# A change to a kernel

A Trainium2 kernel in raw Bass. Each change is traced through the code before it is run; then its result is given, and at the end why.

## The inputs

From the reference program:

~~~python
D_MODEL = 1024
BATCH = 1
SEQ = 256
DEPTH = 1
CTX_LEN = 256
GRID_W = 64
N_MIXERS = 2
EPS = 1e-6
N_MOD = 6
HG_EXPAND = 128
HG_HEADS = D_MODEL // HG_EXPAND
HG_DV = D_MODEL // HG_HEADS
HG_CHUNK = 64
N_HG_PROJ = 5
POOL_WINDOWS = (2, 4, 8, 16)
POOL_GROUPS = len(POOL_WINDOWS)
POOL_GDIM = D_MODEL // POOL_GROUPS
N_EXPERTS = 16
N_EXPERT_GROUPS = 4
EXPERTS_PER_GROUP = N_EXPERTS // N_EXPERT_GROUPS
TOP_K = 2
D_EXPERT = 256
DEPTH_2 = 4
CHUNK = 64
N_MIXERS_2 = 3
N_RET = (DEPTH_2 + 2) // 3
N_CONV = (DEPTH_2 + 1) // 3
N_SB = DEPTH_2 // 3
RET_HEADS = 4
RET_DK = D_MODEL // RET_HEADS
RET_DV = 2 * D_MODEL // RET_HEADS
ROPE_BASE = 10000.0
CONV_WIDTH = 31
SB_HEADS = 16
SB_DH = D_MODEL // SB_HEADS
SB_BLOCK = 128
D_FF = 4 * D_MODEL
_drawn_inputs = setup_inputs
def setup_inputs(seed=0):
    out = dict(first_inputs(seed))
    for name, value in second_inputs(seed + 1).items():
        if name != "x":
            out[name + "_2"] = value
    return out
def setup_inputs(seed=0):
    import zlib
    import numpy as np
    out = dict(_drawn_inputs(seed))
    spreads = {}
    factors = {'ctx': 3.501,
     'c_ctx': 4.236,
     'hg_lb_fwd': 2.786,
     'hg_lb_bwd': 2.729,
     'ret_q_norm_2': 3.88,
     'ret_k_norm_2': 3.925,
     'ret_gn_w_2': 4.004,
     'ret_gn_b_2': 7.964,
     'conv_pw1_b_2': 8.0,
     'conv_dw_b_2': 5.817,
     'conv_ln_w_2': 5.491,
     'conv_ln_b_2': 8.0,
     'conv_pw2_b_2': 7.091,
     'sb_q_norm_2': 8.0,
     'sb_k_norm_2': 26.847,
     'final_norm_2': 8.208}
    for name, (base, spread) in spreads.items():
        noise = np.random.default_rng([zlib.crc32(name.encode()), seed]).standard_normal(out[name].shape)
        drawn = base * np.exp(spread * noise) if base else spread * noise
        out[name] = __import__('jax').numpy.asarray(drawn.astype(out[name].dtype))
    for name, factor in factors.items():
        out[name] = (out[name] * factor).astype(out[name].dtype)
    return out
~~~

## The kernel

This version passes the check below. Parts that the changes do not touch are left out, as marked.

~~~python
from contextlib import ExitStack
import concourse.bass as bass
from concourse import mybir
F32 = mybir.dt.float32
F32R = mybir.dt.float32r
I32 = mybir.dt.int32
ALU = mybir.AluOpType
ACT = mybir.ActivationFunctionType
AX = mybir.AxisListType.X
MUL, ADD, SUB = ALU.mult, ALU.add, ALU.subtract
D = 1024
EPS = 1e-6
# ... lines 13 to 40 left out
    def at(self, *event):
        return self.sem, self.table[event] if self.counted else 1
    def last(self):
        return self.sem, self.n
# ... lines 45 to 50 left out
    def all(self, n):
        return self.sem, 16 * n
# ... lines 53 to 56 left out
    def hold(self, pe, bank, *use):
        for name, value in self.freed.get(self.now.get(bank), ()):
            pe.wait_ge(self.signals[name].sem, value)
        self.now[bank] = use
        self.place[use] = bank
        return bank
# ... lines 63 to 66 left out
    def of(self, *use):
        return self.place.get(use, 0)
    def free(self, use, *signals):
        self.freed[use] = [(s.name, s.n) for s in signals]
# ... lines 71 to 159 left out
def build(nc, I, out, table):
    with ExitStack() as ctx:
        sem = lambda n: ctx.enter_context(nc.semaphore(n))
        sb = lambda n, s, d=F32: ctx.enter_context(nc.sbuf_tensor(n, s, d))
# ... lines 164 to 168 left out
        prj, trn, mm = signal("pe_project"), signal("pe_transpose"), signal("pe_product")
        whi_, ahi, aps, act = signal("act_weight_hi"), signal("act_hi"), signal("act_evacuate"), signal("act_other")
        wlv, vlo, vps, xr, vec = (signal("dve_weight_lo"), signal("dve_lo"), signal("dve_evacuate"),
                                  signal("dve_residual"), signal("dve_other"))
        plo, pmod = signal("pool_lo"), signal("pool_modulation")
        s_mod = [sem(f"mod{i}_landed") for i in range(4)]
        s_ld = [sem(f"raw{i}_landed") for i in range(NR + 2)]
        first, rows, xin, consts = (Landed(sem(n)) for n in ("first_landed", "rows_landed", "x_landed", "consts_landed"))
        gateb, router, fgl = (Landed(sem(n)) for n in ("gate_landed", "router_landed", "final_g_landed"))
# ... lines 178 to 180 left out
        banks = Banks(signals, table.setdefault("place", {}), table.setdefault("freed", {}))
        bank = [ctx.enter_context(nc.psum_tensor(f"bank{i}", [128, 512], F32)) for i in range(8)]
        X = [sb(f"X{i}", [128, D])[:, :] for i in range(2)]
# ... lines 184 to 188 left out
        CST = sb("CST", [128, C_END])
        PRM = sb("PRM", [128, 540])
        SM = sb("SM", [128, 256])
        CS = sb("CS", [128, 32], F32R)
        ARENA = sb("ARENA", [128, 14848])
        RBC = sb("RBC", [128, 256])
        MR = sb("MR", [4, 512])
        GI = sb("GI", [1, 8], I32)
        G1B, G2B = sb("G1B", [128, D]), sb("G2B", [128, D])
        ar = lambda o, n: ARENA[:, o:o + n]
        ident, ones, blk = CST[:, 0:128], CST[:, 128:256], CST[:, 256:384]
        f32 = lambda ap: ap.bitcast(F32)
        two = lambda ap: ap.rearrange("p (m n) -> p m n", m=2)
# ... lines 202 to 226 left out
        col, pt, at = {}, [], 0
# ... lines 228 to 238 left out
        HX, HC = [h[:, :, 0:256] for h in H16], [h[:, :, 256:512] for h in H16]
        Y8 = [eight(h[:, :]) for h in (YH, YL)]
        eps = SM[:, 0:1]
        RW, RB, LT = ar(12544, 128), ar(12672, 16), SM[:, 176:192]
        XN = [ar(1024 * i, 1024) for i in range(2)]
        TMPA = [XN[1][:, 512 * i:512 * i + 512] for i in range(2)]
        FT, FTC = eight(ar(2048, 2048)), eight(ar(8192, 2048))
        ST = SM[:, 160:176]
        cs = SM[:, 2:18].rearrange("p (v k) -> p k v", v=2)
        CSv = CS[:, :].rearrange("p (k v) -> p k v", v=4)
        MODT = SM[:, 80:144].rearrange("p (v t) -> p v t", t=16)
# ... lines 250 to 252 left out
        MS = SM[:, 224:256]
        sh1 = MODT[:, 0, :].rearrange("p (t v) -> p v t", v=2)
        sh2 = MODT[:, 2, :].rearrange("p (t v) -> p v t", v=2)[:, 0, :]
# ... lines 256 to 265 left out
        kd2 = two(ar(13824, 512))
        DEC = SM[:, 144:160]
        HSQ, HSG = ar(9216, 512), ar(9728, 512)
        MRAW = [ar(o, 2048) for o in (10240, 6144, 8192, 12288)]
        MACC = [ar(14336, 512), G2B[:, 0:512]]
# ... lines 271 to 278 stand in the diff
        IOTA, UT, GROW = ar(8576, 640), ar(9216, 128), ar(9344, 8)
        FG = ar(11520, 1024)
        z = lambda k, n: ar(9472 + k, n)
        sg, sel, rk, wts = z(0, 32), z(32, 32), z(64, 32), z(96, 32)
        cc1, cc2 = z(128, 128), z(256, 128)
# ... lines 284 to 290 stand in the diff
        def y_of(b, h):
            if h == 0:
                return YB0
            return [t[:, 2048 + 512 * (b % 4):2560 + 512 * (b % 4)] for t in (HH, HL)]
        TG = [two(ar(9472 + 1024 * i, 512)) for i in range(2)]
        TU = [two(ar(9472 + 1024 * i + 512, 512)) for i in range(2)]
# ... lines 297 to 305 left out
        EQ, RK = SM[:, 240:248].rearrange("p (h i) -> p h i", i=2), SM[:, 248:256].rearrange("p (h i) -> p h i", i=2)
# ... lines 307 to 322 left out
        GQK = SM[:, 222:223]
# ... lines 324 to 353 left out
        def sync_program(sp):
            state, moe = {}, base["moe"]
# ... lines 356 to 369 left out
            def load_mod(n):
                c, half = 4 + n // 2, n % 2
# ... lines 372 to 403 left out
            sp.dma_start(G1B[:, :], bm[0:1, 2048:3072].to_broadcast([128, 1024])).then_inc(*gateb())
            sp.dma_start(LT, I["consts"][:, C_LT:C_LT + 16]).then_inc(*router())
            for i in range(13, len(items)):
# ... lines 407 to 413 left out
                if i == moe + 15:
                    sp.wait_ge(*mm.at("mod_late", 11, 1))
                    sp.dma_start(FG, I["final_g"].rearrange("(o n) -> o n", o=1).to_broadcast([128, 1024])).then_inc(
                        *fgl())
                if i == moe + NR + 2:
                    sp.wait_ge(*xr.at("x", "hg", 0))
                    sp.dma_start(RW, I["router_w"].rearrange("(k p) e -> p k e", p=128)).then_inc(*router())
                    sp.dma_start(RB, I["router_b"].rearrange("(o e) -> o e", o=1).to_broadcast([128, 16])).then_inc(
                        *router())
                    sp.dma_start(G2B[:, :], bm[0:1, 5120:6144].to_broadcast([128, 1024])).then_inc(*gateb())
                    sp.dma_start(ar(8576, 776), I["consts"][:, C_MOE:C_MOE + 776]).then_inc(*router())
# ... lines 425 to 428 left out
                if i == base["conv"] + NR + 2:
                    quiet(BEFORE["conv"])
                    sp.dma_start(BO, I["conv_pw2_b_2"].to_broadcast([128, 1024])).then_inc(*convc())
# ... lines 432 to 436 left out
            sp.dma_start(FN, I["final_norm_2"].rearrange("(o n) -> o n", o=1).to_broadcast([128, 1024])).then_inc(*finl())
            for i in range(2):
                sp.wait_ge(*vec.at("final", i))
# ... lines 440 to 446 stand in the diff
                nk = items[i][1]
                if i in whole:
                    pe.wait_ge(s_ld[place[i]], 16 * had[i])
                    return i, [raw[place[i]][:, :].rearrange("p (k n) -> p k n", k=nk)]
                pe.wait_ge(*wlow(i))
                return i, [w[turn_of[i] % NS][:, :].rearrange("p (k n) -> p k n", k=nk) for w in (whi, wlo)]
# ... lines 453 to 503 left out
            def norm(stage, xs, before=None, late=False):
# ... lines 505 to 517 left out
            def mod_rows(c):
                b = banks.next(pe, SIDE, "mod_rows", c)
                if c == 0:
                    pe.wait_ge(*vec.at("cs"))
                for half in range(2):
                    i, (w,) = take()
                    for k in range(4):
                        x = pe.matmul(bank[b][0:4, :], f32(CSv[:, 4 * half + k, :]), w[:, k, :], start=half == 0 and k == 0,
                                      stop=half == 1 and k == 3)
                    x.then_inc(*prj("item", i))
                prj.also("mod_rows", c)
# ... lines 529 to 620 left out
            def hgrn():
# ... lines 622 to 658 left out
                pe.wait_ge(*consts.all(1))
# ... lines 660 to 676 left out
                for j in range(4):
                    pe.wait_ge(*vlo.at("hg_y", j))
                    proj_a("hg", Y8, 2 * j, j == 0, j == 3)
                    if j == 0:
                        sums(3, 4)
# ... lines 682 to 697 stand in the diff
                    rows4 = (MR[:, :], G1B[0:4, 0:512])[c - 10]
                    pe.matmul(bank[3][:, :], CST[0:4, C_SEL:C_SEL + 128], rows4, start=True, stop=True).then_inc(
                        *trn("mod_cols", c))
                def gathered(b, piece, bk):
                    banks.hold(pe, bk, "gather", b, piece)
# ... lines 703 to 719 stand in the diff
                        banks.hold(pe, ps, "hidden", n)
                        if n % 4 == 0:
# ... lines 722 to 730 left out
                def turn(n):
                    bk = 1 if n < 19 else 6
# ... lines 733 to 736 left out
                    x.then_inc(*trn("moe_turn", n))
# ... lines 738 to 755 left out
                def scatter(b, h):
                    y = y_of(b, h)
                    pe.wait_ge(*ahi.at("moe_y", b, h))
                    if b == 0 and h == 0:
                        pe.wait_ge(*aps.at("places", 2))
                    for part in range(2):
                        if part:
                            pe.wait_ge(*vlo.at("moe_y", b, h))
                        for m in range(2):
                            q = 2 * m + h
                            if b == 0 and part == 0:
                                banks.hold(pe, q, "acc", "moe", q)
                            x = pe.matmul(bank[q][:, :], PT[b][:, 128 * m:128 * m + 128], y[part], start=b == 0 and part == 0,
                                          stop=b == 4 and part == 1)
                            if b == 4 and part == 1:
# ... lines 771 to 797 stand in the diff
                pe.matmul(bank[3][:, 0:4], UT, g[0], start=True, stop=True)
                pe.matmul(bank[3][:, 4:8], ones, g[0], start=True, stop=False)
# ... lines 800 to 817 stand in the diff
                        hidden(n, 0)
                    if n:
# ... lines 820 to 826 left out
                        down(n - 1)
                    if n % 4 in (1, 2) and b < 4:
# ... lines 829 to 834 stand in the diff
                        scatter(b - 1, 0)
                scatter(4, 0)
                scatter(4, 1)
            def ffn(i):
                st = ("ffn", i)
                norm(st, X, BEFORE[st], late=True)
# ... lines 841 to 849 left out
            def ret(i):
                st = ("ret", i)
                norm(st, X, BEFORE[st], late=True)
                def squares(h8):
                    b = banks.next(pe, RING, "squares", i, h8)
                    pe.wait_ge(*aps.at("square", st, h8))
# ... lines 856 to 1040 left out
        def scalar_program(ac):
# ... lines 1042 to 1050 left out
            def take(count=1):
                for _ in range(count):
                    i = state["next"]
                    state["next"] += 1
                    for n in due[i]:
                        split(n)
            def square_half(x, n, stage=None):
                ac.wait_ge(*act.last())
                ac.activation(XN[0][:, 0:512], x, ACT.Square, accum_out=ST[:, n:n + 1]).then_inc(*act("x2", stage, n))
# ... lines 1060 to 1062 left out
            def rstd(stage):
                ac.wait_ge(*vec.at("mean2", stage))
                ac.activation(ST[:, 12:14], ST[:, 10:12], ACT.Sqrt, bias=eps, scale=1.0 / D).then_inc(*act("rms", stage))
# ... lines 1066 to 1071 left out
            def add_out(stage):
                for q in (0, 2, 1, 3):
                    ac.wait_ge(*xr.at("x", stage, q))
                    m, h = q // 2, q % 2
                    square_half(X[m][:, 512 * h:512 * h + 512], q, stage)
# ... lines 1077 to 1114 left out
            def hgrn():
# ... lines 1116 to 1176 left out
                def high(p):
                    s = slice(2 * p, 2 * p + 2)
                    ac.wait_ge(*vec.at("hg_y", p))
                    ac.copy(Y8[0][:, s, :], QO[:, s, :]).then_inc(*ahi("hg_y", p))
                for u in range(8):
                    p = READ_OUT.get(u)
                    ac.wait_ge(*trn.at("kdt", u, 0))
                    b = banks.of("kdt", u, 0)
                    ac.copy(KDT[:, 0, :, :], bank[b][:, :]).then_inc(*aps("kdt", u))
# ... lines 1186 to 1188 left out
                    if p is not None:
                        ac.wait_ge(*mm.at("state", u))
# ... lines 1191 to 1195 left out
                    if p is not None:
# ... lines 1197 to 1199 left out
                        high(p)
                take()
                squares(3)
                silu_gate(3)
                take()
# ... lines 1205 to 1216 stand in the diff
                    ac.wait_ge(*mm.at("gather", b, piece))
                    if b:
                        ac.wait_ge(*vlo.at("h", b - 1, piece))
                    for k in range(4 * piece, 4 * piece + 4):
                        o = 128 * (k % 4)
                        ac.activation(FTB[:, 128 * k:128 * k + 128], bank[bk][:, o:o + 128], ACT.Identity,
                                      scale=MS[:, 16 + k:17 + k], bias=sh2[:, k:k + 1]).then_inc(*act("ftb", b, piece))
                    banks.free(("gather", b, piece), act)
                def high(b, piece):
                    ac.wait_ge(*(vec if b == 0 and piece else act).at("ftb", b, piece))
                    o = 512 * piece
                    ac.copy(HT[b % 2][0][:, 4 * piece:4 * piece + 4, :], FTB[:, o:o + 512]).then_inc(*ahi("h", b, piece))
                def outputs(b, h):
                    ac.wait_ge(*prj.at("moe_y", b, h))
                    if b and h == 0:
                        ac.wait_ge(*mm.at("scatter", b - 1, 0))
# ... lines 1233 to 1276 stand in the diff
                        bk = banks.of("moe_turn", n - 1)
                        ac.wait_ge(*trn.at("moe_turn", n - 1))
# ... lines 1279 to 1290 stand in the diff
                outputs(4, 1)
                add_out("moe")
                rstd("first")
                for h in range(2):
                    for i in range(2):
                        ac.wait_ge(*xr.at("x", "first", 2 * i + h))
                        square_half(X[i][:, 512 * h:512 * h + 512], 2 * i + h, "first")
# ... lines 1298 to 1312 left out
            def ret(i):
                st = ("ret", i)
                norm(st, H8, late=True)
                for h8 in range(8):
# ... lines 1317 to 1324 left out
                    for m in range(2):
                        ac.activation(QG[h8 % 2][:, m, :], bank[b][:, 256 * m:256 * m + 256], ACT.Identity,
                                      scale=prm(gain, 2 * i + m)).then_inc(*aps("gained", st, h8))
                    if h8 >= 2:
                        ac.wait_ge(*mm.at("squares", i, h8 - 2))
                    ac.activation(SQ2[h8 % 2], bank[b][:, :], ACT.Square).then_inc(*aps("square", st, h8))
                    banks.free(("b", (st, "qk", h8), 0), aps)
                for c in range(2):
# ... lines 1333 to 1336 left out
                    for q in (1, 3):
                        m, h = q // 2, q % 2
                        ac.wait_ge(*prj.at("acc", (st, "v", c), q))
                        ac.activation(VV[:, m, 1024 * c + 512 * h:1024 * c + 512 * h + 512], bank[q][:, :], ACT.Identity,
                                      scale=ST[:, 8 + m:9 + m]).then_inc(*aps("v", st, c, q))
# ... lines 1342 to 1346 left out
                for h in range(5):
                    if h < 4:
# ... lines 1349 to 1352 left out
                        for m in range(2):
                            ac.activation(SM[:, 218 + m:219 + m], SM[:, 215 + 2 * m:216 + 2 * m], ACT.Sqrt,
                                          bias=EQ[:, h, m:m + 1]).then_inc(*act("stats", st, h))
# ... lines 1356 to 1358 left out
                    if h < 4:
                        for jj in range(2):
# ... lines 1361 to 1364 left out
                            for m in range(2):
                                f = 4 * h + 2 * jj + m
                                ac.activation(YT[:, 2 * jj + m, :], bank[b][:, 256 * m:256 * m + 256], ACT.Identity,
                                              scale=prm("ret_gn_w_2", 16 * i + f),
                                              bias=prm("ret_gn_b_2", 16 * i + f)).then_inc(*aps("turn", st, h, jj))
# ... lines 1370 to 1379 left out
            def conv():
# ... lines 1381 to 1388 left out
                for j in range(4):
# ... lines 1390 to 1394 left out
                    for m in range(2):
                        ac.activation(CG[:, m, :], bank[b][:, 256 * m:256 * m + 256], ACT.Sigmoid,
                                      bias=prm("conv_pw1_b_2", 8 + 2 * j + m)).then_inc(*aps("conv_g", j))
# ... lines 1398 to 1442 left out
                    ac.activation(SQ3[n % 2], bank[b][:, :], ACT.Square).then_inc(*aps("square", "sb", n))
# ... lines 1444 to 1468 left out
                def high(q):
                    b = banks.of("sb_y", q)
                    ac.wait_ge(*mm.at("sb_y", 4 * q + 3))
                    ac.copy(Y8[0][:, 2 * q:2 * q + 2, :], bank[b][:, :]).then_inc(*ahi("sb_y", q))
# ... lines 1473 to 1506 left out
        def vector_program(ve):
# ... lines 1508 to 1514 left out
            def take(count=1):
                for _ in range(count):
                    i = state["next"]
                    state["next"] += 1
                    for n in due[i]:
                        split(n)
            def own(ins):
                ins.then_inc(*vec())
                ve.wait_ge(*vec.last())
# ... lines 1524 to 1529 left out
            def rstd(stage, before, at=0):
                ve.wait_ge(*act.at("x2", before, at + 3))
                p = ST[:, at:at + 4].rearrange("p (i h) -> p i h", h=2)
                ve.tensor_tensor(ST[:, 10:12], p[:, :, 0], p[:, :, 1], ADD).then_inc(*vec("mean2", stage))
                ve.wait_ge(*act.at("rms", stage))
                ve.reciprocal(ST[:, 8:10], ST[:, 12:14]).then_inc(*vec("rstd", stage))
# ... lines 1536 to 1564 left out
                            x.then_inc(*vps("ft", stage, q))
# ... lines 1566 to 1574 left out
            def add_out(stage, gate=None, bias=None):
                for q in (0, 2, 1, 3):
                    ve.wait_ge(*prj.at("acc", stage, q))
                    m, h = q // 2, q % 2
                    x = X[m][:, 512 * h:512 * h + 512]
                    g = slice(512 * h, 512 * h + 512)
                    if gate is not None:
                        ve.tensor_tensor(TMPA[m], bank[q][:, :], gate[:, g], MUL).then_inc(*vps())
                        banks.free(("acc", stage, q), vps)
                        ve.wait_ge(*vps.last())
                        ve.tensor_tensor(x, x, TMPA[m], ADD).then_inc(*xr("x", stage, q))
                    elif bias is not None:
                        ve.tensor_tensor(x, x, bank[q][:, :], ADD).then_inc(*vps())
                        banks.free(("acc", stage, q), vps)
                        ve.wait_ge(*vps.last())
                        ve.tensor_tensor(x, x, bias[:, g], ADD).then_inc(*xr("x", stage, q))
                    else:
                        ve.tensor_tensor(x, x, bank[q][:, :], ADD).then_inc(*xr("x", stage, q))
                        banks.free(("acc", stage, q), xr)
# ... lines 1594 to 1684 left out
            def hgrn():
# ... lines 1686 to 1697 left out
                def modulated(v, q):
                    stage, ft = (("hg_x", FT), ("hg_c", FTC))[v]
                    for k in (2 * q, 2 * q + 1):
                        ve.tensor_scalar(ft[:, k, :], ft[:, k, :], MS[:, 8 * v + k:8 * v + k + 1], sh1[:, v, k:k + 1], MUL,
                                         ADD).then_inc(*vec("ft", stage, q))
                def low_part(v, q):
                    stage, ft, dst = (("hg_x", FT, HX), ("hg_c", FTC, HC))[v]
# ... lines 1705 to 1772 left out
                def scales(p):
                    ve.wait_ge(*act.at("hg_scales", p))
                    ve.reciprocal(HRS, HRS).then_inc(*vec("hg_scales", p))
                def scaled(p):
# ... lines 1777 to 1779 left out
                    ve.tensor_tensor(QO[:, y, :], QO[:, y, :], two(bank[b][:, :]), MUL).then_inc(*vec("hg_y", p))
# ... lines 1781 to 1807 left out
                take()
                mean(3)
# ... lines 1810 to 1816 stand in the diff
            def rank(dst, v, n, tie, c1, c2):
                g = v.shape[1]
                vi = v.rearrange("p g (i j) -> p g i j", j=1).to_broadcast([128, g, n, n])
                vj = v.rearrange("p g (i j) -> p g i j", i=1).to_broadcast([128, g, n, n])
                tt = tie.rearrange("p (g i j) -> p g i j", g=1, i=n).to_broadcast([128, g, n, n])
# ... lines 1822 to 1826 left out
            def moe():
                def low(b, piece):
                    o = 512 * piece
                    hh, hl = HT[b % 2]
                    ve.wait_ge(*ahi.at("h", b, piece))
                    ve.tensor_tensor(hl[:, 4 * piece:4 * piece + 4, :], FTB[:, o:o + 512].rearrange("p (k n) -> p k n", k=4),
                                     f32(hh[:, 4 * piece:4 * piece + 4, :]), SUB).then_inc(*vlo("h", b, piece))
                def outputs(b, h):
                    y = y_of(b, h)
# ... lines 1836 to 1860 stand in the diff
                own(ve.tensor_scalar(rk, rk, 1.5, None, ALU.is_lt))
                own(ve.tensor_tensor(sel, sel, rk, MUL))
                own(ve.tensor_reduce(gs, quads(sel), AX, ADD))
                rank(quads(gr), quads(gs), 4, LT, c1[:, 0:2], c2[:, 0:2])
                own(ve.tensor_scalar(gr, gr, 0.5, None, ALU.is_lt))
# ... lines 1866 to 1869 left out
                own(ve.tensor_reduce(base_, quads(gx), AX, ADD))
                own(ve.tensor_scalar(away, base_, -1.0, 384.0, MUL, ADD))
                ve.wait_ge(*mm.at("counts"))
                own(ve.tensor_tensor(cnt, bank[3][:, 0:8], gr, MUL))
                own(ve.tensor_reduce(rank_, quads(cnt), AX, ADD))
                own(ve.tensor_scalar(over, rank_, 127.5, None, ALU.is_ge))
# ... lines 1876 to 1893 stand in the diff
                    ve.tensor_scalar(FTB[:, 128 * k:128 * k + 128], bank[5][:, o:o + 128], MS[:, 16 + k:17 + k],
                                     sh2[:, k:k + 1], MUL, ADD).then_inc(*vec("ftb", 0, 1))
# ... lines 1896 to 1917 stand in the diff
                        take()
                    if n:
                        bk = banks.of("moe_turn", n - 1)
                        ah, al = AT_[(n - 1) % 2]
                        ve.wait_ge(*ahi.at("moe_at", n - 1))
# ... lines 1923 to 1928 stand in the diff
                        ve.wait_ge(*prj.at("hidden", n, 1))
                        if n >= 2:
                            ve.wait_ge(*trn.at("moe_turn", n - 2))
# ... lines 1932 to 1937 stand in the diff
                outputs(4, 1)
                ve.wait_ge(*fgl.all(1))
                add_out("moe", gate=G2B)
                rstd("first", "moe")
                ve.wait_ge(*vec.last())
                for h in range(2):
                    for i in range(2):
                        x = X[i][:, 512 * h:512 * h + 512]
                        ve.scalar_tensor_tensor(x, x, ST[:, 8 + i:9 + i], FG[:, 512 * h:512 * h + 512], MUL, MUL).then_inc(
                            *xr("x", "first", 2 * i + h))
            def ffn(i):
                st = ("ffn", i)
                norm(st, prm("norm_ffn_2", 8 * i, 8), None, H8, BEFORE[st], late=True, ft_free=BEFORE_NORM[st])
                for j in range(16):
# ... lines 1952 to 1957 left out
                    ve.scalar_tensor_tensor(tr, two(bank[b][:, :]), 0.0, rbc2, ALU.max, MUL).then_inc(*vps(st, j))
                    banks.free(("b", (st, j), 0), vps)
                    ve.wait_ge(*vps.last())
# ... lines 1961 to 1967 left out
            def ret(i):
                st = ("ret", i)
                norm(st, prm("norm_mix_2", 24 * i, 8), None, H8, BEFORE[st], late=True, ft_free=BEFORE_NORM[st])
                ve.wait_ge(*retc[i].all(1))
# ... lines 1972 to 2169 left out
                def low(q):
                    b = banks.of("sb_y", q)
                    ve.wait_ge(*ahi.at("sb_y", q))
                    y = slice(2 * q, 2 * q + 2)
                    ve.tensor_tensor(Y8[1][:, y, :], two(bank[b][:, :]), f32(Y8[0][:, y, :]), SUB).then_inc(*vlo("sb_y", q))
                    banks.free(("sb_y", q), vlo)
# ... lines 2176 to 2228 left out
            def own(ins):
                ins.then_inc(*pmod())
                po.wait_ge(*pmod.last())
# ... lines 2232 to 2312 left out
~~~

## The check

Each version is built for the chip and then run in the instruction-level simulator with its race detector on. The run must end, and the outputs must be finite and agree with the reference within bounds. A version can fail by a data race, a semaphore race, a deadlock, NaN or inf, wrong values, a read of memory that it has not written, or a refusal by the build. The simulator fills memory that was never written with NaN and refuses most reads of bytes that still belong to an earlier tile.

## Change 1, to the kernel above

~~~diff
--- before.py
+++ after.py
@@ -271,8 +271,10 @@
         raw += [ar(12688, 2048), ar(5632, 2048)]
         MLATE = [ar(o, 2048) for o in (4352, 6400, 10240, 12688)]
         HRS = SM[:, 50:54]
-        PL = [ar(4352 + 640 * i, 640) for i in range(2)]
+        PL = [ar(640 * i, 640) for i in range(2)]
+        PG = [ar(4352 + 640 * i, 640) for i in range(2)]
         PT = [YH[:, 1024 + 256 * b:1280 + 256 * b] for b in range(4)] + [YL[:, 1024:1280]]
+        PLACES = ((4,), (0, 1), (2, 3))
         FTB = ar(2048, 1024)
         HT = [[eight(h[:, 1024 * i:1024 * i + 1024]) for h in (HH, HL)] for i in range(2)]
         YB0 = [t[:, 512:1024] for t in (YH, YL)]
@@ -284,7 +286,7 @@
         gs, gr, gx, cnt, cwt, tot = z(384, 8), z(392, 8), z(400, 8), z(408, 8), z(416, 8), z(424, 4)
         den, rank_, over, spot, base_, away = (z(432 + 2 * k, 2) for k in range(6))
         CW = SM[:, 18:38]
-        rw = RW.rearrange("p (k e) -> p k e", k=8)
+        rw, rws = (t.rearrange("p (k e) -> p k e", k=8) for t in (RW, z(448, 128)))
         AG = [ar(9472 + 512 * i, 256) for i in range(2)]
         AU = [ar(9472 + 512 * i + 256, 256) for i in range(2)]
         AT_ = [[t[:, 256 * i:256 * i + 256].rearrange("p (k n) -> p k n", k=2) for t in (YH, YL)] for i in range(2)]
@@ -440,7 +442,7 @@
                 sp.dma_start(out[0, 128 * i:128 * i + 128, :], XN[i]).then_inc(s_out, 16)
             sp.wait_ge(s_out, 32)
         def tensor_program(pe):
-            state = {"next": 0}
+            state = {"next": 0, "late": 0}
             def take():
                 i = state["next"]
                 state["next"] += 1
@@ -682,16 +684,19 @@
                     if j == 1:
                         spread(3, 5)
             def moe():
-                def mod_late(c, half):
-                    if half == 0:
-                        banks.hold(pe, 7, "mod_rows", c)
-                    t = 2 * (c - 10) + half
-                    pe.wait_ge(s_mod[t], 64)
-                    w = MLATE[t].rearrange("p (k n) -> p k n", k=4)
-                    for k in range(4):
-                        x = pe.matmul(bank[7][0:4, :], f32(CSv[:, 4 * half + k, :]), w[:, k, :], start=half == 0 and k == 0,
-                                      stop=half == 1 and k == 3)
-                    x.then_inc(*mm("mod_late", c, half))
+                def mod_late(count):
+                    for n in range(state["late"], state["late"] + count):
+                        c, k = 10 + n // 8, n % 8
+                        bk = (0, 2)[c - 10]
+                        if k == 0:
+                            banks.hold(pe, bk, "mod_rows", c)
+                        if k % 4 == 0:
+                            pe.wait_ge(s_mod[n // 4], 64)
+                        w = MLATE[n // 4][:, 512 * (n % 4):512 * (n % 4) + 512]
+                        x = pe.matmul(bank[bk][0:4, :], f32(CSv[:, k, :]), w, start=k == 0, stop=k == 7)
+                        if n % 4 == 3:
+                            x.then_inc(*mm("mod_late", c, k // 4))
+                    state["late"] += count
                 def mod_spread(c):
                     banks.hold(pe, 3, "mod_cols", c)
                     pe.wait_ge(*act.at("mod_rows", c))
@@ -703,17 +708,25 @@
                     for k in range(4 * piece, 4 * piece + 4):
                         c = slice(128 * k, 128 * k + 128)
                         for i in range(2):
-                            p = PL[i][:, 128 * b:128 * b + 128]
+                            p = PG[i][:, 128 * b:128 * b + 128]
                             o = bank[bk][:, 128 * (k % 4):128 * (k % 4) + 128]
-                            x = pe.matmul(o, XN[i][:, c], p, start=i == 0, stop=i == 1)
+                            x = pe.matmul(o, X[i][:, c], p, start=i == 0, stop=i == 1)
                     x.then_inc(*mm("gather", b, piece))
                 def places(r):
                     banks.hold(pe, 3, "places", r)
-                    for b in range(2 * r, min(2 * r + 2, 5)):
+                    for b in PLACES[r]:
                         for i in range(2):
                             x = pe.transpose(bank[3][:, 256 * (b % 2) + 128 * i:256 * (b % 2) + 128 * i + 128],
                                              PL[i][:, 128 * b:128 * b + 128], ident)
+                    if r == 0:
+                        for b in range(1, 5):
+                            x = weights_of(b, 256 + 4 * b)
                     x.then_inc(*trn("places", r))
+                def weights_of(b, o):
+                    for i in range(2):
+                        x = pe.matmul(bank[3][:, o:o + 4], PL[i][:, 128 * b:128 * b + 128], cwt[:, 4 * i:4 * i + 4],
+                                      start=i == 0, stop=i == 1)
+                    return x
                 def hidden(n, up):
                     b, ps = n // 4, 6 + n % 2
                     if not up:
@@ -771,27 +784,32 @@
                                 x.then_inc(*prj("acc", "moe", q))
                     if b < 4:
                         x.then_inc(*mm("scatter", b, h))
-                mod_late(10, 0)
                 for q in range(4):
                     b = banks.hold(pe, (4, 5, 6, 1)[q], "norm", "moe", q)
-                    pe.wait_ge(*act.at("xn", q // 2))
-                    pe.wait_ge(*vec.at("xn", q // 2))
+                    pe.wait_ge(*xr.at("x", "hg", q // 2))
+                    pe.wait_ge(*xr.at("x", "hg", 2 + q // 2))
                     for m in range(2):
                         for i in range(2):
                             k = 2 * q + m
                             x = pe.transpose(bank[b][:, 256 * m + 128 * i:256 * m + 128 * i + 128],
-                                             XN[i][:, 128 * k:128 * k + 128], ident)
+                                             X[i][:, 128 * k:128 * k + 128], ident)
                     x.then_inc(*trn("norm", "moe", q))
-                banks.hold(pe, 2, "router")
+                    if q == 1:
+                        mod_late(1)
+                banks.hold(pe, 7, "router")
                 pe.wait_ge(*router.all(4))
                 for k in range(8):
+                    x = pe.matmul(bank[7][:, 32:48], sh2[:, k:k + 1].to_broadcast([128, 128]), rw[:, k, :], start=k == 0,
+                                  stop=k == 7)
+                pe.wait_ge(*vec.at("rws"))
+                for k in range(8):
                     if k % 2 == 0:
-                        pe.wait_ge(*(vec, act)[k // 2 % 2].at("ft", "moe", k // 2))
+                        pe.wait_ge(*(aps if k < 4 else vps).at("ft", "moe", k // 2))
                     for i in range(2):
-                        x = pe.matmul(bank[2][:, 16 * i:16 * i + 16], FT[:, k, 128 * i:128 * i + 128], rw[:, k, :],
+                        x = pe.matmul(bank[7][:, 16 * i:16 * i + 16], FT[:, k, 128 * i:128 * i + 128], rws[:, k, :],
                                       start=k == 0 and i == 0, stop=k == 7, skip_group_check=True)
                 x.then_inc(*mm("router"))
-                mod_late(10, 1)
+                mod_late(5)
                 banks.hold(pe, 3, "counts")
                 pe.wait_ge(*vec.at("groups"))
                 g = [gr[:, 4 * i:4 * i + 4] for i in range(2)]
@@ -800,18 +818,14 @@
                 pe.matmul(bank[3][:, 4:8], UT, g[1], start=False, stop=True)
                 pe.matmul(bank[3][:, 8:12], ones, g[0], start=True, stop=False)
                 pe.matmul(bank[3][:, 8:12], ones, g[1], start=False, stop=True).then_inc(*mm("counts"))
-                mod_late(11, 0)
+                mod_late(2)
                 pe.wait_ge(*vec.at("places", 0))
                 gathered(0, 0, 4)
                 gathered(0, 1, 5)
-                mod_late(11, 1)
-                banks.hold(pe, 2, "weights")
-                pe.wait_ge(*vec.at("places", 1))
-                for b in range(5):
-                    for i in range(2):
-                        x = pe.matmul(bank[2][:, 4 * b:4 * b + 4], PL[i][:, 128 * b:128 * b + 128],
-                                      cwt[:, 4 * i:4 * i + 4], start=i == 0, stop=i == 1)
-                x.then_inc(*mm("weights"))
+                pe.wait_ge(*vec.at("chosen"))
+                banks.hold(pe, 3, "weights")
+                weights_of(0, 0).then_inc(*mm("weights"))
+                mod_late(3)
                 for n in range(21):
                     b = n // 4
                     if n < 20:
@@ -829,6 +843,8 @@
                         gathered(b + 1, n % 4 - 1, 3)
                     if n in (0, 3, 4):
                         places((0, 3, 4).index(n))
+                    if n in (0, 3):
+                        mod_late((2, 3)[n // 3])
                     if n in (7, 8):
                         mod_spread(n + 3)
                     if n % 4 == 1 and n > 4:
@@ -1205,12 +1221,12 @@
                 scales(3)
                 take()
                 high(3)
-                take(2)
-                add_out("hg")
+                take()
             def moe():
                 def mod_rows(c):
                     ac.wait_ge(*mm.at("mod_late", c, 1))
-                    ac.copy((MR[:, :], G1B[0:4, 0:512])[c - 10], bank[7][0:4, :]).then_inc(*act("mod_rows", c))
+                    ac.copy((MR[:, :], G1B[0:4, 0:512])[c - 10], bank[(0, 2)[c - 10]][0:4, :]).then_inc(
+                        *act("mod_rows", c))
                     banks.free(("mod_rows", c), act)
                 def modulated(b, piece):
                     bk = banks.of("gather", b, piece)
@@ -1233,44 +1249,32 @@
                     if b == 4 and h:
                         ac.wait_ge(*mm.at("scatter", 0, 1))
                     ac.copy(y_of(b, h)[0], bank[4 + h][:, :]).then_inc(*ahi("moe_y", b, h))
-                rstd("moe")
-                ac.wait_ge(*vec.at("rstd", "moe"))
-                ac.wait_ge(*act.last())
-                for h in range(2):
-                    c = slice(512 * h, 512 * h + 512)
-                    ac.mul(XN[0][:, c], X[0][:, c], ST[:, 8:9]).then_inc(*act("xn", h))
-                ac.wait_ge(*vec.at("ms2"))
-                for q in (1, 3):
+                def square(q):
+                    ac.wait_ge(*xr.at("x", "hg", q))
+                    m, h = q // 2, q % 2
+                    square_half(X[m][:, 512 * h:512 * h + 512], q, "hg")
+                def rows_out(q):
                     b = banks.of("norm", "moe", q)
                     ac.wait_ge(*trn.at("norm", "moe", q))
-                    for m in range(2):
-                        k = 2 * q + m
-                        ac.activation(FT[:, k, :], bank[b][:, 256 * m:256 * m + 256], ACT.Identity,
-                                      scale=MS[:, 16 + k:17 + k], bias=sh2[:, k:k + 1]).then_inc(*act("ft", "moe", q))
-                    banks.free(("norm", "moe", q), act)
+                    ac.copy(FT[:, 2 * q:2 * q + 2, :], bank[b][:, :]).then_inc(*aps("ft", "moe", q))
+                    banks.free(("norm", "moe", q), aps)
+                square(0)
+                square(2)
+                rows_out(0)
+                rows_out(1)
+                square(1)
+                square(3)
+                rstd("moe")
                 take()
-                ac.wait_ge(*mm.at("router"))
-                ac.activation(sg, bank[2][:, 0:32], ACT.Sigmoid).then_inc(*aps("router"))
-                banks.free(("router",), aps)
-                mod_rows(10)
+                ac.wait_ge(*vec.at("logits"))
+                ac.activation(sg, sg, ACT.Sigmoid).then_inc(*aps("router"))
+                take()
                 modulated(0, 0)
                 high(0, 0)
                 high(0, 1)
-                mod_rows(11)
+                mod_rows(10)
                 for n in range(21):
                     b = n // 4
-                    if n % 4 == 1 and n > 4:
-                        outputs(b - 1, 0)
-                        outputs(b - 1, 1)
-                    if n % 4 in (2, 3) and b < 4:
-                        modulated(b + 1, n % 4 - 2)
-                        high(b + 1, n % 4 - 2)
-                    if n in (1, 4, 5):
-                        r = (1, 4, 5).index(n)
-                        ac.wait_ge(*trn.at("places", r))
-                        for y in range(2 * r, min(2 * r + 2, 5)):
-                            ac.copy(PT[y], bank[3][:, 256 * (y % 2):256 * (y % 2) + 256]).then_inc(*aps("places", r))
-                        banks.free(("places", r), aps)
                     if 0 < n < 20:
                         take()
                     if n:
@@ -1279,12 +1283,27 @@
                         if n > 2:
                             ac.wait_ge(*prj.at("down", n - 3))
                         ac.copy(AT_[(n - 1) % 2][0], bank[bk][:, 0:256]).then_inc(*ahi("moe_at", n - 1))
+                    if n % 4 == 1 and n > 4:
+                        outputs(b - 1, 0)
+                        outputs(b - 1, 1)
                     if n < 20:
                         take()
                         ac.wait_ge(*prj.at("hidden", n, 1))
                         if n >= 2:
                             ac.wait_ge(*vps.at("moe_act", n - 2))
                         ac.activation(AG[n % 2], bank[6 + n % 2][:, 0:256], ACT.Silu).then_inc(*aps("moe", n))
+                    if n in (1, 4, 5):
+                        r = (1, 4, 5).index(n)
+                        ac.wait_ge(*trn.at("places", r))
+                        for y in PLACES[r]:
+                            ac.copy(PT[y], bank[3][:, 256 * (y % 2):256 * (y % 2) + 256]).then_inc(*aps("places", r))
+                        if r:
+                            banks.free(("places", r), aps)
+                    if n % 4 in (2, 3) and b < 4:
+                        modulated(b + 1, n % 4 - 2)
+                        high(b + 1, n % 4 - 2)
+                    if n == 4:
+                        mod_rows(11)
                     if n:
                         take()
                 outputs(4, 0)
@@ -1810,7 +1829,7 @@
                 scales(3)
                 take()
                 scaled(3)
-                take(2)
+                take()
                 ve.scalar_tensor_tensor(MS[:, 16:24], MODT[:, 3, :].rearrange("p (t v) -> p v t", v=2)[:, 0, :], 1.0,
                                         prm("norm2_g", 0, 8), ADD, MUL).then_inc(*vec("ms2"))
                 add_out("hg", gate=G1B)
@@ -1836,25 +1855,33 @@
                     ve.wait_ge(*ahi.at("moe_y", b, h))
                     ve.tensor_tensor(y[1], bank[4 + h][:, :], f32(y[0]), SUB).then_inc(*vlo("moe_y", b, h))
                     banks.free(("moe_y", b, h), vlo)
+                def rows_out(q):
+                    b = banks.of("norm", "moe", q)
+                    ve.wait_ge(*trn.at("norm", "moe", q))
+                    ve.tensor_copy(FT[:, 2 * q:2 * q + 2, :], two(bank[b][:, :])).then_inc(*vps("ft", "moe", q))
+                    banks.free(("norm", "moe", q), vps)
+                ve.wait_ge(*router.all(4))
+                ve.wait_ge(*vec.at("ms2"))
+                ve.tensor_tensor(rws, rw, MS[:, 16:24].rearrange("p (k e) -> p k e", e=1).to_broadcast([128, 8, 16]),
+                                 MUL).then_inc(*vec("rws"))
+                rows_out(2)
+                rows_out(3)
                 rstd("moe", "hg")
                 ve.wait_ge(*vec.last())
-                for h in range(2):
-                    c = slice(512 * h, 512 * h + 512)
-                    ve.tensor_scalar(XN[1][:, c], X[1][:, c], ST[:, 9:10], None, MUL).then_inc(*vec("xn", h))
-                for q in (0, 2):
-                    b = banks.of("norm", "moe", q)
-                    ve.wait_ge(*trn.at("norm", "moe", q))
-                    for m in range(2):
-                        k = 2 * q + m
-                        ve.tensor_scalar(FT[:, k, :], bank[b][:, 256 * m:256 * m + 256], MS[:, 16 + k:17 + k],
-                                         sh2[:, k:k + 1], MUL, ADD).then_inc(*vec("ft", "moe", q))
-                    banks.free(("norm", "moe", q), vec)
                 take()
+                ve.wait_ge(*mm.at("router"))
+                for i in range(2):
+                    e = slice(16 * i, 16 * i + 16)
+                    ve.tensor_scalar(sg[:, e], bank[7][:, e], ST[:, 8 + i:9 + i], None, MUL).then_inc(*vec())
+                ve.wait_ge(*vec.last())
+                shifts = bank[7][:, 32:48].rearrange("p (i e) -> p i e", i=1).to_broadcast([128, 2, 16])
+                ve.tensor_tensor(sg.rearrange("p (i e) -> p i e", i=2), sg.rearrange("p (i e) -> p i e", i=2), shifts,
+                                 ADD).then_inc(*vec("logits"))
+                banks.free(("router",), vec)
                 halves = lambda ap: ap.rearrange("p (i e) -> p i e", i=2)
                 quads = lambda ap: ap.rearrange("p (g e) -> p g e", e=4)
                 c1, c2 = (t.rearrange("p (g i j) -> p g i j", g=8, i=4) for t in (cc1, cc2))
                 ve.wait_ge(*aps.at("router"))
-                ve.wait_ge(*router.all(4))
                 bias = RB.rearrange("p (i e) -> p i e", i=1).to_broadcast([128, 2, 16])
                 own(ve.tensor_tensor(halves(sel), halves(sg), bias, ADD))
                 rank(quads(rk), quads(sel), 4, LT, c1, c2)
@@ -1876,18 +1903,26 @@
                 own(ve.tensor_tensor(spot, rank_, base_, ADD))
                 own(ve.tensor_tensor(over, over, away, MUL))
                 own(ve.tensor_tensor(spot, spot, over, ADD))
-                ve.wait_ge(*mm.at("mod_late", 10, 1))
-                for c, n in ((0, 128), (128, 512)):
-                    for i in range(2):
-                        ve.tensor_scalar(PL[i][:, c:c + n], IOTA[:, c:c + n], spot[:, i:i + 1], None,
-                                         ALU.is_equal).then_inc(*vec("places", c // 128))
-                    if c == 0:
-                        own(ve.tensor_tensor(wts, rk, sg, MUL))
-                        own(ve.tensor_reduce(den, halves(wts), AX, ADD))
-                        own(ve.reciprocal(den, den))
-                        own(ve.tensor_tensor(halves(wts), halves(wts),
-                                             den.rearrange("p (i e) -> p i e", e=1).to_broadcast([128, 2, 16]), MUL))
-                        own(ve.tensor_reduce(quads(cwt), wts.rearrange("p (i g j) -> p i j g", i=2, g=4), AX, ADD))
+                ve.wait_ge(*mm.at("mod_late", 10, 0))
+                for i in range(2):
+                    ve.tensor_scalar(PG[i][:, 0:128], IOTA[:, 0:128], spot[:, i:i + 1], ST[:, 8 + i:9 + i], ALU.is_equal,
+                                     MUL).then_inc(*vec("places", 0))
+                own(ve.tensor_tensor(wts, rk, sg, MUL))
+                own(ve.tensor_reduce(den, halves(wts), AX, ADD))
+                own(ve.reciprocal(den, den))
+                own(ve.tensor_tensor(halves(wts), halves(wts),
+                                     den.rearrange("p (i e) -> p i e", e=1).to_broadcast([128, 2, 16]), MUL))
+                own(ve.tensor_reduce(quads(cwt), wts.rearrange("p (i g j) -> p i j g", i=2, g=4), AX, ADD))
+                for i in range(2):
+                    ve.tensor_scalar(PL[i], IOTA, spot[:, i:i + 1], None, ALU.is_equal).then_inc(*vec())
+                own(ve.tensor_scalar(tot[0:1, :], bank[3][0:1, 8:12], 128.5, None, ALU.is_ge))
+                own(ve.tensor_tensor(tot[0:1, :], tot[0:1, :], GROW[0:1, 0:4], MUL))
+                own(ve.tensor_reduce(den[0:1, 0:1], tot[0:1, :], AX, ADD))
+                ve.tensor_scalar(GI[0:1, 0:1], den[0:1, 0:1], 1.0 / 128, None, MUL).then_inc(*vec("chosen"))
+                banks.free(("counts",), vec)
+                for i in range(2):
+                    ve.tensor_scalar(PG[i][:, 128:640], IOTA[:, 128:640], spot[:, i:i + 1], ST[:, 8 + i:9 + i],
+                                     ALU.is_equal, MUL).then_inc(*vec("places", 1))
                 ve.wait_ge(*mm.at("gather", 0, 1))
                 for k in range(4, 8):
                     o = 128 * (k % 4)
@@ -1896,22 +1931,13 @@
                 banks.free(("gather", 0, 1), vec)
                 low(0, 0)
                 low(0, 1)
-                own(ve.tensor_scalar(tot[0:1, :], bank[3][0:1, 8:12], 128.5, None, ALU.is_ge))
-                banks.free(("counts",), vec)
-                own(ve.tensor_tensor(tot[0:1, :], tot[0:1, :], GROW[0:1, 0:4], MUL))
-                own(ve.tensor_reduce(den[0:1, 0:1], tot[0:1, :], AX, ADD))
-                ve.tensor_scalar(GI[0:1, 0:1], den[0:1, 0:1], 1.0 / 128, None, MUL).then_inc(*vec("chosen"))
                 ve.wait_ge(*mm.at("weights"))
-                ve.tensor_copy(CW, bank[2][:, 0:20]).then_inc(*vps("weights"))
+                ve.tensor_copy(CW[:, 0:4], bank[3][:, 0:4]).then_inc(*vps("weights"))
                 banks.free(("weights",), vps)
                 ve.wait_ge(*vps.last())
+                take()
                 for n in range(21):
                     b = n // 4
-                    if n % 4 == 1 and n > 4:
-                        outputs(b - 1, 0)
-                        outputs(b - 1, 1)
-                    if n % 4 in (2, 3) and b < 4:
-                        low(b + 1, n % 4 - 2)
                     if n in (8, 9):
                         mod_cols(n + 2)
                     if 0 < n < 20:
@@ -1923,6 +1949,9 @@
                         ve.tensor_tensor(al, bank[bk][:, 0:256].rearrange("p (k n) -> p k n", k=2), f32(ah), SUB).then_inc(
                             *vlo("moe_at", n - 1))
                         banks.free(("moe_turn", n - 1), vlo)
+                    if n % 4 == 1 and n > 4:
+                        outputs(b - 1, 0)
+                        outputs(b - 1, 1)
                     if n < 20:
                         take()
                         ve.wait_ge(*aps.at("moe", n))
@@ -1932,6 +1961,13 @@
                         ve.scalar_tensor_tensor(AU[n % 2], AG[n % 2], CW[:, n:n + 1], bank[6 + n % 2][:, 256:512], MUL,
                                                 MUL).then_inc(*vps("moe_act", n))
                         banks.free(("hidden", n), vps)
+                    if n == 1:
+                        ve.wait_ge(*aps.at("places", 0))
+                        ve.tensor_copy(CW[:, 4:20], bank[3][:, 260:276]).then_inc(*vps("weights"))
+                        banks.free(("places", 0), vps)
+                        ve.wait_ge(*vps.last())
+                    if n % 4 in (2, 3) and b < 4:
+                        low(b + 1, n % 4 - 2)
                     if n:
                         take()
                 outputs(4, 0)
~~~

### Trace

1. The diff, hunk by hunk.
 - PL moves to `ar(640*i, 640)`, PG takes 4352..5632, and `PLACES` is new.
 - `rws = z(448,128)`.
 - State gains "late".
 - `mod_late(count)` works on banks 0 and 2, one matmul per k.
 - `gathered` reads X and PG. `places` follows PLACES, and r=0 adds `weights_of(1..4)` in bank 3.
 - The norm transposes read X. The router sits in bank 7 with a shift group in columns 32:48. The weights for b=0 sit in bank 3.
 - PE loop: `mod_late` at n=0 and n=3.
 - ACT: the "hg" squares are inlined, FT copies are plain, the sigmoid runs in place, and the loop is reordered.
 - DVE: `rws`, logits, PG and PL builds, "chosen" earlier, CW in two copies, loop reordered.

2. Does PL at 0..1280 collide with XN? XN[0][:, 0:512] is the scratch of `square_half`, and TMPA[0] is 1024..1536. DVE builds PL after `rstd("moe", "hg")`, which waits for `act.at("x2", "hg", 3)`. Square 3 is the last, and each square waits for `act.last()`. TMPA belongs to DVE itself, and its last "hg" read increments xr, which squares 1 and 3 wait on. This closes.

3. Does PG overwrite a late weight? PG 4352..5632 lies in MLATE[0], 4352..6400. `mod_late` reads MLATE[0] for n=0..3 and increments ("mod_late", 10, 0) at n=3. DVE waits for that event before PG. MLATE[1] starts at 6400. This closes.

4. The `mod_late` counts are 1+5+2+3+2+3 = 16. The first 8 go to bank 0 and finish before the gathers. The other 8 go to bank 2 and finish at PE n=3. ACT takes `mod_rows(10)` before its loop and `mod_rows(11)` at n=4. The first printed accumulator use of banks 0 and 2, `scatter(0, 0)`, comes at n=5, and its hold carries the act signal. SP waits for ("mod_late", 11, 1) at item moe+15, while PE has used about 11 MoE items by n=3. The look-ahead of the splits is in lines left out.

5. Norm transposes: q=0,1 read columns 0..511 and wait for xr "hg" 0 and 2; q=2,3 read columns 512..1023 and wait for 1 and 3. X is final there.

6. Router algebra: rstd·Σ x·ms·w + Σ sh2·w equals the former logits. The broadcast stationary operand gives each of the 128 output rows the same shift sum. In bank 7 the shift group ends before the start at k=0, i=0. The Trainium skill's page on PSUM says such a start clears bits, not data, so columns 32:48 survive. The DVE add has one PSUM input. `rws` at 9920..10048 is written after ms2 and the RW load, and PE waits for it.

7. Take counts: ACT had 2+1 and now has 1+1+1; DVE the same. DVE now waits for `router.all(4)` before its second take. Whether SP needs that take's split to reach moe+NR+2 rests on left-out lines, so it stays a small doubt.

8. Does `gathered(1, 0, 3)` at n=1 read PG columns 128:256 without a wait on ("places", 1)? It holds bank 3, last used by `places(0)`, which is freed with vps at the CW copy of DVE n=1. That copy follows the PG writes on DVE, whose queue is strict FIFO according to the Trainium skill's TensorE page. The hold orders it.

9. Bank 3 around `places(0)`: the transposes of b=4 fill columns 0..255, and `weights_of` fills 260..275. ACT copies columns 0:256, DVE waits for ("places", 0) and then copies 260:276. The free covers both readers.

10. The new `weights_of` also reads `cwt`, and it now runs inside the loop. Who owns those bytes then?
 - `cwt` is `z(416,8)`, hence `ar(9472+416, 8)` = 9888..9896.
 - `AU = [ar(9472 + 512*i + 256, 256) ...]`, so AU[0] = 9728..9984, which contains `cwt`.
 - `TG`/`TU` belong to other phases and play no part.

11. Trip n=0 by hand.
 - PE: `hidden(0, 0)`, then lines left out that must hold `hidden(0, 1)`, since only `down`, `gathered`, `places`, `mod_late`, `mod_spread` and scatter follow. Then `places(0)`: hold of bank 3, two transposes, and eight matmuls with moving operand `cwt[:, 4*i:4*i+4]`, signalled only by trn ("places", 0).
 - ACT: waits for prj ("hidden", 0, 1), then writes AG[0] = 9472..9728 and increments aps ("moe", 0).
 - DVE: `ve.wait_ge(*aps.at("moe", n))`, then `scalar_tensor_tensor(AU[n % 2], AG[n % 2], CW[:, n:n + 1], ...)` writes 9728..9984, `cwt` included.

12. Is there a wait of DVE on PE's `cwt` reads before that write? The earlier waits are mm ("weights"), which covers only `weights_of(0, 0)`, and prj ("hidden", 0, 1), which precedes `places(0)` on PE. The moe_turn wait needs n >= 2. The wait for aps ("places", 0), which would imply trn ("places", 0), stands at DVE n=1, after the AU[0] write. In the other direction, the hold of bank 3 waits only for vps ("weights"), which precedes the AU write. So nothing orders the read either before or after the write. In the old code all five weight products ended in mm ("weights"), awaited before the loop; that protection is gone for b=1..4.

13. Could the left-out DVE lines before the AU write hold a wait on trn ("places", 0)? The diff touches none of them, and the event then stood for a different set of transposes with ACT as reader; the printed waits give no such need. AG[0] does not reach 9888, so only the AU[0] write conflicts.

14. ACT and DVE now do `moe_at` before `outputs`. At n=5 PE `down(4)` needs both, and both rest on `turn(4)` and `down(3)`, already issued. No cycle shows.

15. Weighing: the unordered pair is the PE read of `cwt` 9888..9896 in `places(0)` against the DVE write of AU[0] at n=0. It exists on every schedule, so a race detector should meet it first; wrong expert weights for blocks 1..4 would be the consequence where DVE wins. The split look-ahead is a lesser doubt. The forecast is a data race.

Verdict before the run: it fails with a data race (chance of passing: 7 in 100).

### Result

The version failed with a data race.

~~~text
RaceCondition: Single-core race (core 0)
WRITE(ARENA) without proper synchronization with prior op READ(ARENA) which is PE instruction #1598, but this WRITE is only synchronized with PE instructions through #1589.
Prior Instruction I-2625 :  PE Matmult out=[dt.float32@bank3_set+272:[[512, 128], [1, 4]]] in=[dt.float32@ARENA_set+9888:[[14848, 128], [1, 4]], dt.float32@ARENA_set+512:[[14848, 128], [1, 128]]] start_tensor_calc=True stop_tensor_calc=False tile_size=(128, 128) tile_position=(0, 0) 
Current Instruction I-16818 : DVE TensorScalarPtr wait:S[pe_project]>=37 out=[dt.float32@ARENA_set+9728:[[14848, 128], [1, 256]]] in=[dt.float32@ARENA_set+9472:[[14848, 128], [1, 256]], dt.float32@SM_set+18:[[256, 128], [1, 1]], dt.float32@bank6_set+256:[[512, 128], [1, 256]]] op0=AluOpType.mult reverse0=False op1=AluOpType.mult reverse1=False apply_transpose=False is_tensor_scalar_addr=False is_scalar_tensor_tensor=True is_tensor_tensor_scan=False negate_second_output=False  update:S[dve_evacuate]++1
~~~

## Trying a fix

Step 12 found it. PE #1598 is `weights_of(4, 272)`, i=0: 256+4·4, PL at 128·4=512, `cwt` at 9888. DVE writes AU[0] from 9728, knowing PE through #1589. It must await ("places", 0) before that write.

~~~diff
--- before.py
+++ after.py
@@ -1959,4 +1959,6 @@
                         if n >= 2:
                             ve.wait_ge(*trn.at("moe_turn", n - 2))
+                        if n == 0:
+                            ve.wait_ge(*trn.at("places", 0))
                         ve.scalar_tensor_tensor(AU[n % 2], AG[n % 2], CW[:, n:n + 1], bank[6 + n % 2][:, 256:512], MUL,
                                                 MUL).then_inc(*vps("moe_act", n))
~~~

The transpose signal sits on the last product of `weights_of(4, 272)`, so the wait covers all eight reads of `cwt`. `places(0)` itself needs only the first CW copy, which DVE issues before its loop, so no cycle shows. No count or space changes. The main risk is a second fault that this race hid, most likely in the reordered loop, the moved banks or the split look-ahead in left-out lines. Chance of passing: 77 in 100.

The patched version deadlocked.

~~~text
DeadlockException: Deadlock detected!
simulate(): machine quiescent with 21 timeline(s) still parked — deadlock:
  core 0 I-14110: parked on SemWait { wait: SyncWait { sync_type: semaphore, id: 121, ant_name: Some("raw3_landed"), wait_mode: sem_ge_imm, wait_value: Some(16), wait_reg: None }, receive_overhead_ns: 4 }
  core 0 I-16833: parked on SemWait { wait: SyncWait { sync_type: semaphore, id: 103, ant_name: Some("act_weight_hi"), wait_mode: sem_ge_imm, wait_value: Some(32), wait_reg: None }, receive_overhead_ns: 7 }
  core 0 I-16835: parked on DeviceAcquire { device: Engine { engine: DVE, component: WAIT_STAGE }, role: OTHER, parts: DeviceParts { mask: 65535, mode: 0 } }
  core 0 I-16837: parked on DeviceAcquire { device: Engine { engine: DVE, component: WAIT_STAGE }, role: OTHER, parts: DeviceParts { mask: 65535, mode: 0 } }
[cut]
~~~

### A second try, on top of the first

The `cwt` race is gone; a deadlock that it hid now shows. The message, cut after four entries, parks I-14110 on `raw3_landed` for 16 and a later DVE instruction, I-16833, on `act_weight_hi` for 32. A value of 16 is a first landing. Likely raw3 is the appended slot `ar(12688, 2048)`, the same bytes as MLATE[3], and its load stands behind SP's wait for ("mod_late", 11, 1). The change delayed that event from before the loop to PE n=3. Likely a scalar `take()` at about n=1 or 2 already splits an item in raw3. ACT then stops, DVE gets no high part, and PE cannot reach n=3: a cycle. One repair is to finish the late products before that take. Five at n=0 do so and keep them in the loop.

~~~diff
--- before.py
+++ after.py
@@ -844,6 +844,6 @@
                     if n in (0, 3, 4):
                         places((0, 3, 4).index(n))
-                    if n in (0, 3):
-                        mod_late((2, 3)[n // 3])
+                    if n == 0:
+                        mod_late(5)
                     if n in (7, 8):
                         mod_spread(n + 3)
~~~

The counts stay 1+5+2+3+5 = 16, and bank 2 remains untouched by others until `scatter(0, 0)`. ACT and DVE passed n=0 before they parked, so PE should reach the event without the stuck item. The working kernel issued the same products before its loop, so their loads should land in time. The risk is a look-ahead or load gate in left-out lines, or another hidden fault; a pass is still more likely. Chance of passing: 77 in 100.

The patched version passed the check.

The run confirms both patches in the simulator; the patched version was not run on a chip. The race wait is needed order and cures that fault. Finishing `mod_late` at n=0 breaks the deadlock, but gives up the change's spread of the last three products to n=3. The second try guessed at left-out lines for raw3's address, its load and the take. "ACT and DVE passed n=0 before they parked" is likewise inferred, since the message names no trip.

## Why change 1 failed

The rule comes from the code and the first message: a write needs a wait that covers another engine's earlier read of the same bytes. Before the change all five weight products ended in mm ("weights"), awaited before the loop.

The second rule is that a producer's event must not stand behind work that needs the load which that event releases. SP waits for ("mod_late", 11, 1) before raw3's first load. The kernel before the change issued that event before the loop, so no expert item of the loop stood in front of it. With only that event moved from n=3 to n=0 between the two patched runs, the deadlock went away. Which item closed the cycle rests on left-out lines.

A chip is exposed to the race too. The architecture page of the Trainium skill calls unsynchronised access by independent engines a real hazard, so blocks 1..4 could get wrong expert weights (not run).

The trace in hindsight. The forecast was right. Steps 10 to 12 decided it and hold. Recounted, the addresses, the sixteen `mod_late` matmuls and the three takes per engine all hold. "about 11 MoE items by n=3" in step 4 and "`TG`/`TU` belong to other phases" in step 10 rest on left-out lines, and step 13 also infers past them. Step 14 leaves out a product: at n=5 the printed ACT wait `prj.at("down", n - 3)` is for `down(2)`, beside the `down(3)` that `outputs` rests on. Since `down(2)` is issued earlier, no cycle follows there. The split look-ahead doubt of step 4 was well placed: with the race mended the kernel deadlocked, and ending `mod_late` at PE n=0 let it pass. The patched version keeps DVE's `router.all(4)` wait before its second take, so the doubt of step 7 closes in the simulator only.

To carry over. When a product is moved from before a loop into one of its trips, compute the byte range of each operand against the loop's own scratch buffers, and check that the scratch writer waits for the moved reads rather than for an earlier event on the same engine. Check also which loads wait for the moved product's event, and whether the loop needs one of them before that trip.
